# A change to a kernel

A Trainium2 kernel in raw Bass. Each change is traced through the code before it is run; then its result is given, and at the end why.

## The inputs

From the reference program:

~~~python
D_MODEL = 1024
BATCH = 1
SEQ = 1024
DEPTH = 1
N_MEM = 256
HEAD_DIM = 64
BLOCK = 128
WINDOW = 128
WIN_HEADS = 4
WIN_KV_HEADS = 2
DIFF_HEADS = 4
DIFF_QK_DIM = 64
DIFF_V_DIM = 2 * DIFF_QK_DIM
RWKV_HEADS = 4
RWKV_HEAD = 64
W_LORA = 64
A_LORA = 64
G_LORA = 128
X_HEADS = 4
X_HEAD_DIM = 128
D_FF = -(-8 * D_MODEL // (3 * 256)) * 256
RMS_EPS = 1e-6
GN_EPS = 64e-5
WIN_WIDTH = WIN_HEADS * HEAD_DIM
DIFF_WIDTH = DIFF_HEADS * DIFF_V_DIM
RWKV_WIDTH = RWKV_HEADS * RWKV_HEAD
MIX_WIDTH = WIN_WIDTH + DIFF_WIDTH + RWKV_WIDTH
RWKV_IN = 3 * RWKV_WIDTH + W_LORA + A_LORA + G_LORA
IN_SIZES = (WIN_WIDTH, WIN_KV_HEADS * HEAD_DIM, WIN_KV_HEADS * HEAD_DIM,
            2 * DIFF_HEADS * DIFF_QK_DIM, 2 * DIFF_HEADS * DIFF_QK_DIM, DIFF_WIDTH, RWKV_IN)
IN_WIDTH = sum(IN_SIZES)
RWKV_SIZES = (RWKV_WIDTH, RWKV_WIDTH, RWKV_WIDTH, W_LORA, A_LORA, G_LORA)
kernel_name = 'hybrid_parallel_heads_bidir_encoder'
f32 = jnp.float32
~~~

The reference program's inputs, by name, type and shape:

~~~text
x: float32 [1, 1024, 1024]
mem: float32 [1, 256, 1024]
norm_mix: float32 [1, 1024]
w_in: float32 [1, 1024, 3072]
win_sink: float32 [1, 4]
diff_lq1: float32 [1, 64]
diff_lk1: float32 [1, 64]
diff_lq2: float32 [1, 64]
diff_lk2: float32 [1, 64]
diff_subln: float32 [1, 128]
rwkv_conv: float32 [1, 3, 1024]
rwkv_w0: float32 [1, 2, 256]
rwkv_w_up: float32 [1, 2, 64, 256]
rwkv_a0: float32 [1, 2, 256]
rwkv_a_up: float32 [1, 2, 64, 256]
rwkv_g_up: float32 [1, 128, 256]
rwkv_k_k: float32 [1, 256]
rwkv_k_a: float32 [1, 256]
rwkv_r_k: float32 [1, 4, 64]
rwkv_ln_g: float32 [1, 256]
rwkv_ln_b: float32 [1, 256]
w_out: float32 [1, 1024, 1024]
norm_cross: float32 [1, 1024]
norm_mem: float32 [1024]
x_wq: float32 [1, 1024, 512]
x_wkv: float32 [1, 1024, 1024]
x_wo: float32 [1, 512, 1024]
norm_ffn: float32 [1, 1024]
ffn_w_gu: float32 [1, 1024, 5632]
ffn_w_down: float32 [1, 2816, 1024]
norm_final: float32 [1024]
~~~

## The kernel

This version passes the check below. Parts that the changes do not touch are left out, as marked.

~~~python
import math
from contextlib import ExitStack
import concourse.bass as bass
from concourse import mybir
F32 = mybir.dt.float32
F32R = mybir.dt.float32r
ALU = mybir.AluOpType
ACT = mybir.ActivationFunctionType
AX_X = mybir.AxisListType.X
P = 128
D = 1024
T = 1024
NT = T // P
# ... lines 14 to 23 left out
C = 64
NCH = T // C
LEVELS = [2, 4, 8, 16, 32]
E05 = math.exp(-0.5)
LAM_INIT = 0.8 - 0.6 * math.exp(-0.3 * 0)
FF_ITERS = DFF // PW
C_ID = 0
C_ONES = 128
# ... lines 32 to 37 left out
def build(nc, io):
    out = io["out"]
    ctx = ExitStack()
    with ctx:
        base = 16512
        def at(name, kib, shape, dt=F32):
            return nc.alloc_sbuf_tensor_at(name, [P] + list(shape), dt, offset=base + int(kib * 1024))
        arena_end = 207.8
        ctx.enter_context(nc.sbuf_tensor("arena", [P, int(arena_end * 256)], F32))
        WH = at("WH", 0, [NW, PK, PW], F32R)
# ... lines 48 to 55 stand in the diff
        HL = at("HL", 76, [KD, T], F32R)
        MIX = at("MIX", 108, [8, T])
        BQ = at("BQ", 140, [4, T])
        BK = at("BK", 156, [4, T])
        BV = at("BV", 172, [NT, 512])
# ... lines 61 to 63 left out
        E_ = at("E_", 124, [4, T])
        TAB = at("TAB", 188, [1920])
        AT_ = at("AT_", 195.5, [T])
        OB = at("OB", 199.5, [2, NT, 128])
        KST = at("KST", 0, [2, 2, T], F32R)
        QST = at("QST", 16, [2, 2, 2, 2 * P], F32R)
        CIN = at("CIN", 140, [8, T + 2])
        QW = at("QW", 173, [4, T], F32R)
        KW = at("KW", 189, [2, 2, T], F32R)
        AV = at("AV", 132, [NT, 128])
# ... lines 74 to 92 stand in the diff
                self.QQ = at(n + "QQ", b + 12, [2, 4, P])
                self.RH = at(n + "RH", b + 16, [4, 2, C])
                self.LT = at(n + "LT", b + 18, [4, P])
                self.XX = at(n + "XX", b + 20, [4, P])
                self.WU = at(n + "WU", b + 22, [4, 2, C])
                self.BT = at(n + "BT", 132 + 2 * i, [4, C])
# ... lines 99 to 108 stand in the diff
        AL = at("AL", 124, [4, T], F32R)
        XN2 = at("XN2", 172, [2, D])
        QC = at("QC", 180, [4, T])
        KM = at("KM", 196, [4, MEM])
        VM = at("VM", 200, [2, 512])
# ... lines 114 to 122 left out
        PS = ctx.enter_context(nc.psum_tensor("PS", [P, 8, 512], F32))
        def sem(name):
            return ctx.enter_context(nc.semaphore(name))
        ID = CN[:, C_ID:C_ID + 128]
        ONES = CN[:, C_ONES:C_ONES + 128]
        I64 = CN[:, C_I64:C_I64 + 64]
# ... lines 129 to 134 stand in the diff
        CO = SM[:, 80:96]
        HS, HR = SM[:, 96:104], SM[:, 104:112]
        WM, WSUM, WSNK, WR = (SM[:, c:c + 6] for c in (332, 338, 344, 350))
        CM, CL, CR = (SM[:, c:c + 8] for c in (356, 364, 372))
        MS, MR = SM[:, 268:270], SM[:, 270:272]
        FS, FR = SM[:, 272:280], SM[:, 280:288]
# ... lines 141 to 144 left out
        PTC_CONV, PTC_W0, PTC_A0, PTC_KK, PTC_KA, PTC_RK, PTC_LNG, PTC_LNB = 0, 24, 28, 32, 34, 36, 38, 40
        def col(i):
            return PT[:, i:i + 1]
        raw_full = [sem(f"raw_full{i}") for i in range(NRAW)]
        w_hi, w_lo, w_used = sem("w_hi"), sem("w_lo"), sem("w_used")
        consts_in, vecs_in, tab_in = sem("consts_in"), sem("vecs_in"), sem("tab_in")
# ... lines 151 to 155 left out
        def slab(w, c0, rows=D):
# ... lines 157 to 182 left out
        job_evac = sem("job_evac")
        NJ = len(proj_cols)
# ... lines 185 to 188 left out
        for kind, _ in jobs2:
# ... lines 190 to 194 left out
        for kind, _ in jobs2:
# ... lines 196 to 203 left out
        sq_done, hs_done, hstd, hn_done, ht_done, hm_evac = (sem(k) for k in ("sq_done", "hs_done", "hstd", "hn_done", "ht_done", "hm_evac"))
        lam_s, lam_e = sem("lam_s"), sem("lam_e")
        k_staged, q_staged = sem("k_staged"), sem("q_staged")
        wb_in, qw_lo, w_qk, w_nm, w_exp, w_p, w_tr, w_pt, w_pv, w_mix = (
            sem(k) for k in ("wb_in", "qw_lo", "w_qk", "w_nm", "w_exp", "w_p", "w_tr", "w_pt", "w_pv", "w_mix"))
        NWU = 2 * NT
# ... lines 210 to 213 left out
        pads, r_conv, r_vt, r_vte, r_sq, r_kn, r_std, r_act, r_kk = (
            sem(k) for k in ("pads", "r_conv", "r_vt", "r_vte", "r_sq", "r_kn", "r_std", "r_act", "r_kk"))
        r_z, r_sig, r_c, r_exp, r_pre, r_scm, r_eh = (sem(k) for k in ("r_z", "r_sig", "r_c", "r_exp", "r_pre", "r_scm", "r_eh"))
        g_pe, g_act, g_dve, g_pool = ([sem(f"{k}{i}") for i in range(2)] for k in ("g_pe", "g_act", "g_dve", "g_pool"))
        pad_zero, masks_in = sem("pad_zero"), sem("masks_in")
        pad_done = [sem("pad_done0"), sem("pad_done1")]
        c_mm, c_z, y_mm, y_add = sem("c_mm"), sem("c_z"), sem("y_mm"), sem("y_add")
        p_rk, p_mm, p_cen, p_sq, p_std, p_bon, p_y = (sem(k) for k in ("p_rk", "p_mm", "p_cen", "p_sq", "p_std", "p_bon", "p_y"))
# ... lines 222 to 226 left out
        NPR = NT // 2
        LV = len(LEVELS)
        G_PE, G_ACT, G_DVE, G_POOL = 8 + 2 * LV + 2, 3 + LV + 1, 5 + LV + 1, 1 + LV
# ... lines 230 to 235 left out
        def _(sp):
            def load(p):
                w, r0, c0 = pieces[p]
                if p >= NRAW:
                    sp.wait_ge(w_hi, p - NRAW + 1)
                    sp.wait_ge(w_lo, p - NRAW + 1)
                sp.dma_start(RAW[:, p % NRAW], w[r0:r0 + PK * P, c0:c0 + PW].rearrange("(k p) c -> p k c", p=P)
                             ).then_inc(raw_full[p % NRAW], 16)
            sp.dma_start(XT[:, 0], io["x"][0, 0:P, :]).then_inc(n1.full[0], 16)
            sp.dma_start(GB[:, :], io["norm_mix"][0:1, :].broadcast_to([P, D])).then_inc(gain_in["mix"], 16)
            sp.dma_start(CN[:, :], io["consts"]).then_inc(consts_in, 16)
            sp.dma_start(XT[:, 1], io["x"][0, P:2 * P, :]).then_inc(n1.full[1], 16)
            for p in range(NRAW):
                load(p)
            for tt in range(2, NT):
                sp.wait_ge(n1.xn, tt - 1)
                sp.dma_start(XT[:, tt % 2], io["x"][0, tt * P:(tt + 1) * P, :]).then_inc(n1.full[tt % 2], 16)
            for p in range(NRAW, 4 * NJ):
# ... lines 254 to 260 stand in the diff
            sp.wait_ge(mix_hi, 8)
            sp.dma_start(GBM[:, :], io["norm_mem"].rearrange("(a d) -> a d", a=1).broadcast_to([P, D])).then_inc(gain_in["mem"], 16)
            for tt in range(2):
                sp.dma_start(MX[:, tt], io["mem"][0, tt * P:(tt + 1) * P, :]).then_inc(nm.full[tt], 16)
            sp.dma_start(GBC[:, :], io["norm_cross"][0:1, :].broadcast_to([P, D])).then_inc(gain_in["cross"], 16)
            for p in range(4 * NJ + NRAW, N_LIN + NRAW):
                load(p)
            sp.wait_ge(c_lo, NT)
            sp.dma_start(GBF[:, :], io["norm_ffn"][0:1, :].broadcast_to([P, D])).then_inc(gain_in["ffn"], 16)
            sp.dma_start(GBL[:, :], io["norm_final"].rearrange("(a d) -> a d", a=1).broadcast_to([P, D])).then_inc(gain_in["final"], 16)
            for p in range(N_LIN + NRAW, len(pieces)):
                load(p)
            for tt in range(NT):
                sp.wait_ge(l_o, tt + 1)
                sp.dma_start(out[0, tt * P:(tt + 1) * P, :], FO[:, tt % 2]).then_inc(out_done[tt % 2], 16)
            for s in out_done:
                sp.wait_ge(s, 8 * NT)
        @block.gpsimd
        def _(pool):
            chain = [0]
            def link(ins):
                chain[0] += 1
                ins.then_inc(pool_chain, 1)
                pool.wait_ge(pool_chain, chain[0])
            pool.dma_start(VROWS[0:24, :], io["rwkv_conv"][0].rearrange("j (c p) -> (j c) p", p=P)).then_inc(vecs_in, 16)
            pool.dma_start(VROWS[24:28, :], io["rwkv_w0"][0].rearrange("d (c p) -> (d c) p", p=P)).then_inc(vecs_in, 16)
            pool.dma_start(VROWS[28:32, :], io["rwkv_a0"][0].rearrange("d (c p) -> (d c) p", p=P)).then_inc(vecs_in, 16)
            pool.dma_start(VROWS[32:34, :], io["rwkv_k_k"].rearrange("l (c p) -> (l c) p", p=P)).then_inc(vecs_in, 16)
            pool.dma_start(VROWS[34:36, :], io["rwkv_k_a"].rearrange("l (c p) -> (l c) p", p=P)).then_inc(vecs_in, 16)
# ... lines 290 to 297 stand in the diff
            for i, k in enumerate(("diff_lq1", "diff_lk1", "diff_lq2", "diff_lk2")):
                pool.dma_start(LQ[i], io[k].broadcast_to([P, 64])).then_inc(vecs_in, 16)
            def lo(p):
                pool.wait_ge(w_hi, p + 1)
                pool.tensor_tensor(WL[:, p % NW], RAW[:, p % NRAW], WH[:, p % NW].bitcast(F32), ALU.subtract).then_inc(w_lo, 1)
            for p in range(24):
                lo(p)
            pool.dma_start(TAB[:, :], io["dist"]).then_inc(tab_in, 16)
            pool.wait_ge(w_used, 24)
            pool.wait_ge(w_lo, 24)
            pool.wait_ge(job_evac, 24)
# ... lines 309 to 311 left out
            for h in range(4):
                if h >= 2:
                    pool.wait_ge(qk_done, 16 * (h - 1))
                for c in range(2):
                    same, other = slice(64 * c, 64 * c + 64), slice(64 - 64 * c, 128 - 64 * c)
                    ins = stage(KST[same, h % 2, c, :], KST[other, h % 2, c, :], BK[same, h, :])
                ins.then_inc(k_staged, 1)
                for g in range(4):
# ... lines 320 to 322 left out
                    for c in range(2):
                        same, other = slice(64 * c, 64 * c + 64), slice(64 - 64 * c, 128 - 64 * c)
                        src = BQ[same, h, 2 * P * g:2 * P * (g + 1)]
                        link(stage(QST[same, n % 2, 0, c, :], QST[same, n % 2, 1, c, :], src))
# ... lines 327 to 349 stand in the diff
                ins.then_inc(pad_zero, 1)
                lvl = C_LT[d]
                for m in range(NPR):
                    n = NPR * d + m
                    for i, sl in enumerate(slots):
                        pool.wait_ge(g_pe[i], G_PE * n)
                        pool.wait_ge(g_dve[i], G_DVE * n + 2)
# ... lines 357 to 359 left out
                        pool.tensor_tensor(qt, qt, ID.unsqueeze(1).broadcast_to([P, 4, P]), ALU.subtract).then_inc(g_pool[i], 1)
                        pool.tensor_tensor(sl.LT[:, :, :].rearrange("p u (c k) -> p u c k", c=2), sl.G[:, 0, :, 0, :].rearrange("p u (c k) -> p u c k", c=2),
                                           CN[:, lvl + 64:lvl + 128].unsqueeze(1).unsqueeze(1).broadcast_to([P, 4, 2, C]), ALU.mult).then_inc(g_pool[i], 1)
                    for l in range(1, LV):
                        for i, sl in enumerate(slots):
                            pool.wait_ge(g_pe[i], G_PE * n + 9 + 2 * (l - 1))
                            m0 = lvl + 64 * (l + 1)
                            pool.tensor_tensor(sl.LT[:, :, :].rearrange("p u (c k) -> p u c k", c=2), sl.G[:, 0, :, 0, :].rearrange("p u (c k) -> p u c k", c=2),
                                               CN[:, m0:m0 + 64].unsqueeze(1).unsqueeze(1).broadcast_to([P, 4, 2, C]), ALU.mult).then_inc(g_pool[i], 1)
# ... lines 369 to 373 left out
        def _(act):
            chain = [0]
            done_hi = [0]
            def link(ins):
                chain[0] += 1
                ins.then_inc(act_chain, 1)
                act.wait_ge(act_chain, chain[0])
# ... lines 381 to 407 left out
            def evac_proj(j):
# ... lines 409 to 411 left out
                for i in range(4):
                    ct, half = i // 2, i % 2
                    t0 = half * 512
# ... lines 415 to 426 left out
                    elif c0 == AQ0:
                        for hp in range(2):
                            rows = slice(64 * hp, 64 * hp + 64)
                            a = act.activation(QW[rows, 2 * ct + hp, t0:t0 + 512], bank[i][rows], ACT.Copy, scale=0.125)
                        a.then_inc(job_evac, 1)
                    elif i < 2:
                        t0 = i * 512
# ... lines 434 to 460 left out
            def d_evac(h):
                for b in range(2):
                    act.wait_ge(ht_done, 2 * h + b + 1)
                    act.activation(MIX[:, h, b * 512:b * 512 + 512], PS[:, 7, :], ACT.Copy).then_inc(hm_evac, 1)
            d_exp(0)
            d_exp(1)
            for u in range(32):
                h, qb = u // 8, u % 8
                for b in range(2):
# ... lines 470 to 472 left out
                    act.activation(AT_[:, b * 512:b * 512 + 512], PS[:, 4 + b, :], ACT.Copy).then_inc(at_evac, 1)
# ... lines 474 to 478 left out
                act.activation(OB[:, h % 2, qb, :], PS[:, 6, 0:128], ACT.Copy, scale=CO[:, 4 * (u % 2):4 * (u % 2) + 1]).then_inc(o_evac, 1)
# ... lines 480 to 485 left out
            d_square(3)
            d_std(3)
            d_evac(3)
            act.wait_ge(qk_done, 64)
# ... lines 490 to 495 stand in the diff
                for g in range(2):
                    c = 2 * (u % 3) + g
                    act.activation(WP_[:, u % 3, g, 0:nk * P], WP_[:, u % 3, g, 0:nk * P], ACT.Exp, bias=WM[:, c:c + 1], accum_out=WSUM[:, c:c + 1])
                snk = WSNK[:, 2 * (u % 3):2 * (u % 3) + 2]
                act.activation(snk, snk, ACT.Exp).then_inc(w_exp, 1)
            def w_out_evac(u):
                qb, kv, _, _ = window(u)
                act.wait_ge(w_pv, u + 1)
                act.activation(MIX[:, 4 + kv, qb * P:(qb + 1) * P], PS[:, 6 + u % 2, 0:P], ACT.Copy).then_inc(w_mix, 1)
            w_exps(0)
            w_exps(1)
            for u in range(NWU):
                _, _, _, nk = window(u)
# ... lines 509 to 513 left out
                a = act.activation(WT_[:, u % 2, 0:4, :], PS[:, 4, :].rearrange("p (k q) -> p k q", k=4), ACT.Copy)
                if nk == 3:
                    a = act.activation(WT_[:, u % 2, 4:6, :], PS[:, 5, 0:256].rearrange("p (k q) -> p k q", k=2), ACT.Copy)
                a.then_inc(w_pt, 1)
# ... lines 518 to 550 stand in the diff
                        rows = slice(64 * hp, 64 * hp + 64)
                        for kr in range(2):
                            a = act.activation(sl.PAD[rows, :, hp, kr, :].rearrange("p a (c k) -> p a c k", c=2), KR[rows, kr, :, 2 * t:2 * t + 2, :], ACT.Copy)
                    a.then_inc(pad_done[i], 1)
# ... lines 555 to 558 left out
                for m in range(NPR):
                    n = NPR * d + m
                    pe0 = G_PE * n
                    for i, sl in enumerate(slots):
                        act.wait_ge(g_pe[i], pe0 + 1)
                        act.activation(sl.RH[:, :, 0, :], PS[:, sl.bank + 3, 0:256].rearrange("p (u k) -> p u k", k=C), ACT.Copy)
                        act.activation(sl.BT[:, :, :], PS[:, sl.bank + 3, 256:512].rearrange("p (u k) -> p u k", k=C), ACT.Copy).then_inc(g_act[i], 1)
                    for i, sl in enumerate(slots):
                        act.wait_ge(g_pe[i], pe0 + 7)
                        act.activation(sl.KT[:, :, :], PS[:, sl.bank + 1, 0:256].rearrange("p (u k) -> p u k", k=C), ACT.Copy).then_inc(g_act[i], 1)
                        act.wait_ge(g_pe[i], pe0 + 8)
                        act.activation(sl.RH[:, :, 1, :], PS[:, sl.bank + 2, 0:256].rearrange("p (u k) -> p u k", k=C), ACT.Copy).then_inc(g_act[i], 1)
                    for l in range(LV):
                        for i, sl in enumerate(slots):
                            act.wait_ge(g_pe[i], pe0 + 9 + 2 * l)
                            act.activation(sl.XX[:, :, :].rearrange("p u k -> p (u k)"), PS[:, sl.bank + 3, :], ACT.Copy).then_inc(g_act[i], 1)
# ... lines 575 to 595 left out
            def evac2(j):
                kind, i = jobs2[j]
# ... lines 598 to 617 left out
            def c_exps(qb):
# ... lines 619 to 621 left out
                for h in range(4):
                    c = 4 * (qb % 2) + h
                    a = act.activation(CP[:, qb % 2, h * 256:h * 256 + 256], PS[:, 6 * (qb % 2) + h // 2, 256 * (h % 2):256 * (h % 2) + 256], ACT.Exp,
                                       bias=CM[:, c:c + 1], scale=sc, accum_out=CL[:, c:c + 1])
# ... lines 626 to 672 left out
        def _(dve):
            chain = [0]
            def link(ins):
                chain[0] += 1
                ins.then_inc(dve_chain, 1)
                dve.wait_ge(dve_chain, chain[0])
            TT, TS, STT = dve.tensor_tensor, dve.tensor_scalar, dve.scalar_tensor_tensor
            def norm(nn, src, dst, S, R, gb, gain, hdst, ldst):
                def scale(tt):
# ... lines 682 to 707 left out
            def d_max(u):
# ... lines 709 to 711 left out
                for i, c in enumerate((1, 0)):
# ... lines 713 to 718 left out
                    t0 = 896 - P * qb
                    ins = dve.tensor_tensor_reduce(E_[:, n % 4, :].rearrange("p (b c) -> p b c", c=512), PS[:, 2 * c:2 * c + 2, :],
# ... lines 721 to 725 left out
            def d_sums(h):
                dve.wait_ge(sq_done, h + 1)
                dve.tensor_reduce(HS, BQ[:, h, :].rearrange("p (t c) -> p t c", t=NT), AX_X, ALU.add).then_inc(hs_done, 1)
            def d_scale(h):
# ... lines 730 to 734 left out
                TT(BQ[:, h, :].rearrange("p (t c) -> p t c", t=NT), o, SUB.unsqueeze(1).broadcast_to([P, NT, 128]), ALU.mult).then_inc(hn_done, 1)
            d_max(0)
            d_max(1)
            for u in range(32):
# ... lines 739 to 745 left out
                STT(E_[:, e0, :], E_[:, e1, :], CO[:, k + 2:k + 3], E_[:, e0, :], ALU.mult, ALU.add).then_inc(comb_done, 1)
                if u + 2 < 32:
                    d_max(u + 2)
                if u % 8 == 1 and u > 8:
                    d_sums(u // 8 - 1)
                if u % 8 == 3 and u > 8:
# ... lines 752 to 764 stand in the diff
                    for hp in range(2):
# ... lines 766 to 772 stand in the diff
                dve.wait_ge(w_qk, u + 1)
                if u >= 3:
                    dve.wait_ge(w_tr, u - 2)
                for g in range(2):
                    ins = dve.tensor_tensor_reduce(WP_[:, u % 3, g, 0:n], PS[:, 2 * (u % 2) + g, 0:n], WB_[:, 2 * kv + g, off:off + n], 1.0, -3.0e38,
                                                   ALU.add, ALU.max, m[:, g:g + 1])
# ... lines 779 to 782 left out
                TS(m, m, -1.0, None, ALU.mult).then_inc(w_nm, 1)
            def w_norm(u):
                _, _, _, nk = window(u)
                c = slice(2 * (u % 3), 2 * (u % 3) + 2)
                dve.wait_ge(w_exp, u + 1)
                link(TT(WR[:, c], WSUM[:, c], WSNK[:, c], ALU.add))
# ... lines 789 to 848 stand in the diff
                    dve.wait_ge(masks_in, 16)
                order = list(range(NCH)) if d == 0 else list(range(NCH - 1, -1, -1))
                def chain_step(j):
                    dve.wait_ge(c_mm, (NCH - 2) * d + j)
                    for ct in range(2):
                        ins = STT(KR[:, 0, ct, order[j + 1], :], PS[:, 2, 64 * ct:64 * ct + 64], DD[:, 16 * ct + order[j]:16 * ct + order[j] + 1],
                                  BKt[:, 1, ct, order[j], :], ALU.mult, ALU.add)
                    ins.then_inc(c_z, 1)
                def chain_start(m):
                    for i in range(2):
                        dve.wait_ge(g_dve[i], G_DVE * (NPR * d + m + 1))
                    if m == 0:
                        dve.memset(KR[:, 0, :, order[0], :], 0.0)
                        dve.tensor_copy(KR[:, 0, :, order[1], :], BKt[:, 1, :, order[0], :]).then_inc(c_z, 1)
                def add_y(m):
                    dve.wait_ge(y_mm, NPR * d + m + 1)
                    y = YY[:, :, C * first_chunk(d, m):C * (first_chunk(d, m) + 4)]
                    TT(y, PS[:, 6, :].rearrange("p (a t) -> p a t", a=2), y, ALU.add).then_inc(y_add, 1)
                for m in range(NPR):
                    n = NPR * d + m
                    pe0 = G_PE * n
                    for i, sl in enumerate(slots):
                        for k in range(4):
                            dve.wait_ge(g_pe[i], pe0 + 2 + k)
                            kind, ct = k // 2, k % 2
# ... lines 874 to 898 left out
                    for i, sl in enumerate(slots):
                        t = tile_of(d, m, i)
                        dve.wait_ge(g_pe[i], pe0 + G_PE)
# ... lines 902 to 910 left out
                        if d == 0:
                            dve.tensor_copy(y, h).then_inc(g_dve[i], 1)
                        else:
                            TT(y, h, y, ALU.add).then_inc(g_dve[i], 1)
# ... lines 915 to 918 left out
            dve.wait_ge(y_add, 2 * NPR)
            for ct in range(2):
                ins = STT(CV[:, ct, :], CV[:, ct, :], col(PTC_RK + ct), KS[:, ct, :], ALU.mult, ALU.mult)
            ins.then_inc(p_rk, 1)
            def flat(t):
                return t.rearrange("p a (b c) -> p (a b) c", c=512)
# ... lines 925 to 931 stand in the diff
            link(TT(YY[:, :, :], YY[:, :, :], S2_[:, :, :], ALU.mult))
            for ct in range(2):
                ins = TS(YY[:, ct, :], YY[:, ct, :], col(PTC_LNG + ct), col(PTC_LNB + ct), ALU.mult, ALU.add)
            link(ins)
            dve.wait_ge(p_bon, 1)
            link(TT(YY[:, :, :], YY[:, :, :], S3_[:, :, :], ALU.add))
            dve.wait_ge(p_mm, 4)
            TT(flat(MIX[:, 6:8, :]), PS[:, 4:8, :], flat(YY[:, :, :]), ALU.mult).then_inc(p_y, 1)
            for k in range(8):
                src = (4, 5, 0, 1, 2, 3, 6, 7)[k]
                dve.wait_ge(mix_hi, k + 1)
                TT(HL[:, k, :], MIX[:, src, :], HH[:, k, :].bitcast(F32), ALU.subtract).then_inc(mix_lo, 1)
# ... lines 944 to 947 left out
            def add_x(j, i):
                dve.wait_ge(w_used, end2[j])
                for k in range(4):
                    xs = X[:, 2 * k:2 * k + 2, i * PW:(i + 1) * PW]
                    ins = TT(xs, PS[:, 4 * (j % 2) + k, :].rearrange("p (t c) -> p t c", t=2), xs, ALU.add)
                ins.then_inc(job2_dve, 1)
            dve.wait_ge(x_in, 16 * NT)
# ... lines 955 to 1011 left out
        def _(pe):
# ... lines 1013 to 1108 left out
            for u in range(32):
# ... lines 1110 to 1123 left out
                for kt in range(NT):
                    mm = pe.matmul(PS[:, 6, 0:P], AT_[:, kt * P:(kt + 1) * P], BV[:, kt, h * P:(h + 1) * P], start=(kt == 0), stop=(kt == NT - 1))
                mm.then_inc(pv_done, 1)
                if qb == 4 and h:
                    d_head(h - 1)
            d_head(3)
            pe.wait_ge(hm_evac, 8)
# ... lines 1131 to 1137 stand in the diff
                    pe.wait_ge(w_nm, u - 1)
                for g in range(2):
                    for part in range(2):
                        mm = pe.matmul(PS[:, 2 * (u % 2) + g, 0:nk * P], QW[:, 2 * kv + g, qb * P:(qb + 1) * P], KW[:, kv, part, first * P:(first + nk) * P],
                                       start=part == 0, stop=part == 1, skip_group_check=True)
                mm.then_inc(w_qk, 1)
            def w_values(u):
                qb, kv, first, nk = window(u)
                pe.wait_ge(w_pt, u + 1)
                if u >= 2:
                    pe.wait_ge(w_mix, u - 1)
# ... lines 1149 to 1155 left out
            for u in range(NWU):
                _, _, _, nk = window(u)
# ... lines 1158 to 1162 left out
                for g in range(2):
                    for k in range(nk):
                        i = nk * g + k
                        mm = pe.transpose(PS[:, 4 + i // 4, P * (i % 4):P * (i % 4) + P], WP_[:, u % 3, g, k * P:(k + 1) * P], ID)
                mm.then_inc(w_tr, 1)
                if u:
# ... lines 1169 to 1197 stand in the diff
                def chain_step(j):
                    pe.wait_ge(c_z, (NCH - 1) * d + j)
                    for ct in range(2):
                        for hp in range(2):
                            r = slice(64 * hp, 64 * hp + 64)
                            mm = mm1(PS[r, 2, 64 * ct:64 * ct + 64], BKt[r, 0, ct, order[j], :], KR[r, 0, ct, order[j], :])
# ... lines 1204 to 1212 left out
                for m in range(NPR):
# ... lines 1214 to 1217 left out
                    for i, sl in enumerate(slots):
                        t, b0 = tile_of(d, m, i), sl.bank
                        pe.wait_ge(g_act[i], ac0)
                        pe.wait_ge(g_dve[i], dv0)
# ... lines 1222 to 1226 left out
                        for k in range(4):
                            if k == 3:
                                pe.wait_ge(g_act[i], ac0 + 1)
                            kind, ct = k // 2, k % 2
# ... lines 1231 to 1267 left out
                    for i, sl in enumerate(slots):
                        pe.wait_ge(g_dve[i], dv0 + 5 + LV)
                        if m:
                            pe.wait_ge(*((c_z, (NCH - 1) * d + 4 * m) if i == 0 else (y_add, n)))
                        for u in range(4):
                            mm = mm1(PS[:, sl.bank + 2, P * u:P * u + P], sl.QQ[:, 1, u, :], sl.RH[:, u, :, :].rearrange("p b k -> p (b k)"))
                        mm.then_inc(g_pe[i], 1)
                    for i, sl in enumerate(slots):
                        t, b0 = tile_of(d, m, i), sl.bank
                        pe.wait_ge(g_act[i], ac0 + 4 + LV)
# ... lines 1278 to 1285 left out
                        for ct in range(2):
                            for step in range(3):
                                for hp in range(2):
# ... lines 1289 to 1291 left out
                                    elif step == 1:
                                        mm1(PS[o, b0 + 1, 256 + P * ct:256 + P * ct + P], VT[:, t, 64 * u:64 * u + 64], sl.G[:, 1, u, 1, :], stop=False)
                                    else:
                                        mm = mm1(PS[o, b0 + 1, 256 + P * ct:256 + P * ct + P], sl.WU[:, u, 1, :], sl.G[:, 0, u, 1, :], start=False)
                        mm.then_inc(g_pe[i], 1)
# ... lines 1297 to 1304 stand in the diff
            def head_sums(bank, src):
                for ct in range(2):
                    for half in range(2):
                        mm = pe.matmul(PS[:, bank + 2 * ct + half, :], ONES, src[:, ct, 512 * half:512 * half + 512], start=True, stop=True)
                mm.then_inc(p_mm, 1)
# ... lines 1310 to 1314 left out
            pe.wait_ge(p_bon, 1)
# ... lines 1316 to 1430 left out
def kernel(**inputs):
# ... lines 1432 to 1437 left out
    io = {k[3:]: nc.dram_tensor(k, v.shape, mybir.dt.from_np(v.dtype), kind="ExternalInput").ap() for k, v in arrays.items()}
    io["out"] = nc.dram_tensor("out_x", (1, T, D), F32, kind="ExternalOutput").ap()
# ... lines 1440 to 1442 left out
~~~

## The check

Each version is built for the chip and then run in the instruction-level simulator with its race detector on. The run must end, and the outputs must be finite and agree with the reference within bounds. A version can fail by a data race, a semaphore race, a deadlock, NaN or inf, wrong values, a read of memory that it has not written, or a refusal by the build. The simulator fills memory that was never written with NaN and refuses most reads of bytes that still belong to an earlier tile. The race detector takes semaphore waits and drains, with what follows from them, as order. Queue order serves between TensorE's matmuls and transposes, except in the row-tile case below; on another engine it does not order a compute instruction's write after an earlier compute instruction's read, whatever the distance. It also counts as data races, when nothing orders them, two engines on one PSUM bank and 32-partition quadrant, reads included; two matmuls from different row tiles of one tiling mode into one bank and quadrant; and two Pool instructions in which different Q7 cores both read or both write the same 16 partitions, the cores being counted from each operand's start partition. A wait on an engine's compute instruction covers its earlier compute instructions. Most reads of SBUF or PSUM bytes last written under another tensor's name are refused, padding included.

## Change 1, to the kernel above

~~~diff
--- before.py
+++ after.py
@@ -48,8 +48,8 @@
         WL = at("WL", 12, [NW, PK, PW], F32R)
         RAW = at("RAW", 24, [NRAW, PK, PW])
         CN = at("CN", 30, [C_LEN])
-        WA = at("WA", 35.25, [2, 256])
-        GU = at("GU", 37.25, [256])
+        WA = at("WA", 35.25, [2, 2, 256])
+        GU = at("GU", 39.25, [256])
         BC = at("BC", 38.25, [1024])
         SM = at("SM", 42.25, [432])
         HH = at("HH", 44, [KD, T], F32R)
@@ -74,19 +74,20 @@
         WP_ = at("WP_", 44, [3, 2, 384])
         WT_ = at("WT_", 53, [2, 6, 128])
         WB_ = at("WB_", 59, [4, 384])
-        CV = at("CV", 44, [8, T])
+        CV = CIN[:, :, 2:T + 2]
+        TMP = at("TMP", 136, [T])
         KK = at("KK", 76, [2, T])
         YY = at("YY", 84, [2, T])
         VT = at("VT", 92, [NT, 2 * P])
         KS = at("KS", 100, [2, T])
-        KR = at("KR", 140, [2, 2, NCH, C])
-        BKt = at("BKt", 156, [2, 2, NCH, C])
-        S1_ = at("S1_", 172, [2, T])
-        S2_ = at("S2_", 180, [2, T])
-        S3_ = at("S3_", 188, [2, T])
+        KR = at("KR", 44, [2, 2, NCH, C])
+        BKt = at("BKt", 60, [2, 2, NCH, C])
+        S1_ = at("S1_", 0, [2, T])
+        S2_ = at("S2_", 8, [2, T])
+        S3_ = at("S3_", 16, [2, T])
         class Slot:
             def __init__(self, i):
-                b, n = 172 * i, f"s{i}_"
+                b, n = 172.25 * i, f"s{i}_"
                 self.bank = 4 * i
                 self.G = at(n + "G", b, [2, 4, 2, P])
                 self.PAD = at(n + "PAD", b + 8, [2, 2, 2, P])
@@ -99,10 +100,8 @@
                 self.KT = at(n + "KT", 133 + 2 * i, [4, C])
         slots = [Slot(0), Slot(1)]
         MK = at("MK", 204, [2, MK_LEN])
-        EH = at("EH", 202, [32])
-        DD = at("DD", 202.25, [32])
-        HT = at("HT", 202.5, [32])
-        SCM = at("SCM", 196, [T])
+        KDN = at("KDN", 172.25, [2, T])
+        SCM = at("SCM", 136, [T])
         FO = at("FO", 180, [2, D])
         X = at("X", 140, [NT, D])
         AH = at("AH", 108, [4, T], F32R)
@@ -129,6 +128,7 @@
         SUB, SINK = BC[:, 512:640], BC[:, 640:644]
         LQ = [BC[:, 648 + 64 * i:712 + 64 * i] for i in range(4)]
         SS, RS = SM[:, 0:8], SM[:, 8:16]
+        EH, DD, HT = (SM[:, c:c + 32] for c in (112, 144, 176))
         LAM = SM[:, 16:20]
         MM, NM, LL = SM[:, 20:24], SM[:, 24:28], SM[:, 28:32]
         PT = SM[:, 32:74]
@@ -254,7 +254,7 @@
                 load(p)
             for p in range(4 * NJ, 4 * NJ + NRAW):
                 load(p)
-            sp.wait_ge(y_add, 8)
+            sp.wait_ge(p_y, 1)
             for tt in range(NT):
                 sp.dma_start(X[:, tt], io["x"][0, tt * P:(tt + 1) * P, :]).then_inc(x_in, 16)
             sp.wait_ge(mix_lo, 8)
@@ -290,8 +290,9 @@
             pool.dma_start(VROWS[36:38, :], io["rwkv_r_k"][0].rearrange("(c h) p -> c (h p)", h=2)).then_inc(vecs_in, 16)
             pool.dma_start(VROWS[38:40, :], io["rwkv_ln_g"].rearrange("l (c p) -> (l c) p", p=P)).then_inc(vecs_in, 16)
             pool.dma_start(VROWS[40:42, :], io["rwkv_ln_b"].rearrange("l (c p) -> (l c) p", p=P)).then_inc(vecs_in, 16)
-            pool.dma_start(WA[0:64], io["rwkv_w_up"][0].rearrange("d l c -> l d c")).then_inc(vecs_in, 16)
-            pool.dma_start(WA[64:128], io["rwkv_a_up"][0].rearrange("d l c -> l d c")).then_inc(vecs_in, 16)
+            link(pool.memset(WA[:, :, :, :], 0.0))
+            pool.dma_start(WA[0:64, :, 0], io["rwkv_w_up"][0].rearrange("d l c -> l d c")).then_inc(vecs_in, 16)
+            pool.dma_start(WA[64:128, :, 1], io["rwkv_a_up"][0].rearrange("d l c -> l d c")).then_inc(vecs_in, 16)
             pool.dma_start(GU[:, :], io["rwkv_g_up"][0]).then_inc(vecs_in, 16)
             pool.dma_start(SUB, io["diff_subln"].broadcast_to([P, 128])).then_inc(vecs_in, 16)
             pool.dma_start(SINK, io["win_sink"].broadcast_to([P, 4])).then_inc(vecs_in, 16)
@@ -327,23 +328,22 @@
                         for part in range(2):
                             ins = pool.tensor_copy(QST[other, n % 2, part, c, :], QST[same, n % 2, part, c, :].bitcast(F32))
                     ins.then_inc(q_staged, 1)
-            for p in range(24, 4 * NJ):
+            for p in range(24, 28):
+                lo(p)
+            pool.wait_ge(hm_evac, 8)
+            pool.memset(CIN[:, :, 0:1], 0.0)
+            pool.memset(CIN[:, :, T + 1:T + 2], 0.0).then_inc(pads, 1)
+            for p in range(28, 4 * NJ):
                 lo(p)
             pool.wait_ge(w_used, 4 * NJ)
             pool.dma_start(WB_[:, :, :], io["win_bias"].rearrange("p (h k) -> p h k", h=4)).then_inc(wb_in, 16)
-            pool.memset(CIN[:, :, 0:1], 0.0)
-            pool.memset(CIN[:, :, T + 1:T + 2], 0.0).then_inc(pads, 1)
+            pool.wait_ge(r_conv, 8)
+            link(pool.memset(SCM[:, :], 1.0))
+            pool.memset(SCM[:, 0:T:C], 0.0).then_inc(r_scm, 1)
             for d in range(2):
                 if d == 0:
                     pool.wait_ge(w_mix, NWU)
                     pool.dma_start(MK[:, :, :], io["masks"].rearrange("p (d k) -> p d k", d=2)).then_inc(masks_in, 16)
-                else:
-                    for i in range(2):
-                        pool.wait_ge(g_act[i], G_ACT * NPR)
-                        pool.wait_ge(g_pe[i], G_PE * NPR)
-                        pool.wait_ge(g_dve[i], G_DVE * NPR)
-                link(pool.memset(SCM[:, :], 1.0))
-                pool.memset(SCM[:, 0:T:C], 0.0).then_inc(r_scm, 1)
                 pool.wait_ge(r_pre, d + 1)
                 for sl in slots:
                     ins = pool.memset(sl.PAD[:, :, :, :, :], 0.0)
@@ -490,6 +490,25 @@
             for j in range(6, NJ):
                 hi(min(4 * j + 10, 4 * NJ))
                 evac_proj(j)
+                if j == NJ - 2:
+                    act.wait_ge(r_conv, 7)
+                    act.activation(CV[0:64, 6, :], CV[0:64, 6, :], ACT.Tanh).then_inc(r_act, 1)
+                    act.wait_ge(r_conv, 8)
+                    act.activation(CV[:, 7, :], CV[:, 7, :], ACT.Sigmoid).then_inc(r_act, 1)
+            def r_sigmoids(d):
+                for kind, dst, vec in ((0, S1_, PTC_W0), (1, S3_, PTC_A0)):
+                    for ct in range(2):
+                        act.wait_ge(r_z, 4 * d + 2 * kind + ct + 1)
+                        act.activation(dst[:, ct, :].rearrange("p (b c) -> p b c", c=512), PS[:, 3 * ct:3 * ct + 2, :], ACT.Sigmoid,
+                                       bias=col(vec + 2 * d + ct)).then_inc(r_sig, 1)
+            act.wait_ge(r_sq, 1)
+            act.activation(S2_[:, :, :], KK[:, :, :], ACT.Square).then_inc(r_act, 1)
+            r_sigmoids(0)
+            for b in range(4):
+                act.wait_ge(r_vt, b + 1)
+                act.activation(VT[:, 2 * b:2 * b + 2, :], PS[:, b, :].rearrange("p (t c) -> p t c", t=2), ACT.Copy).then_inc(r_vte, 1)
+            act.wait_ge(r_kn, 1)
+            act.activation(S2_[:, :, :].rearrange("p a (b c) -> p (a b) c", c=512), PS[:, 4:8, :], ACT.Sqrt).then_inc(r_std, 1)
             def w_exps(u):
                 _, _, _, nk = window(u)
                 act.wait_ge(w_nm, u + 1)
@@ -518,33 +537,21 @@
                 if u:
                     w_out_evac(u - 1)
             w_out_evac(NWU - 1)
-            act.wait_ge(r_conv, 1)
-            for b in range(4):
-                act.wait_ge(r_vt, b + 1)
-                act.activation(VT[:, 2 * b:2 * b + 2, :], PS[:, b, :].rearrange("p (t c) -> p t c", t=2), ACT.Copy).then_inc(r_vte, 1)
-            act.wait_ge(r_sq, 1)
-            act.activation(S1_[:, :, :], KK[:, :, :], ACT.Square).then_inc(r_act, 1)
-            act.activation(CV[0:64, 6, :], CV[0:64, 6, :], ACT.Tanh).then_inc(r_act, 1)
-            act.activation(CV[:, 7, :], CV[:, 7, :], ACT.Sigmoid).then_inc(r_act, 1)
-            act.wait_ge(r_kn, 1)
-            act.activation(S2_[:, :, :].rearrange("p a (b c) -> p (a b) c", c=512), PS[:, 4:8, :], ACT.Sqrt).then_inc(r_std, 1)
             for d in range(2):
-                act.wait_ge(r_z, d + 1)
-                if d == 0:
-                    act.wait_ge(r_kk, 1)
-                for ct in range(2):
-                    act.activation(S1_[:, ct, :].rearrange("p (b c) -> p b c", c=512), PS[:, 2 * ct:2 * ct + 2, :], ACT.Sigmoid, bias=col(PTC_W0 + 2 * d + ct))
-                for ct in range(2):
-                    a = act.activation(S3_[:, ct, :].rearrange("p (b c) -> p b c", c=512), PS[:, 4 + 2 * ct:6 + 2 * ct, :], ACT.Sigmoid, bias=col(PTC_A0 + 2 * d + ct))
-                a.then_inc(r_sig, 1)
+                if d:
+                    for i in range(2):
+                        act.wait_ge(g_pe[i], G_PE * NPR)
+                        act.wait_ge(g_dve[i], G_DVE * NPR)
+                    r_sigmoids(1)
+                    act.wait_ge(y_add, NPR)
                 act.wait_ge(r_c, d + 1)
                 c1, cx = ((S2_, 1.0), (S1_, 1.0)) if d == 0 else ((S1_, -1.0), (S2_, -1.0))
                 def v4(t):
                     return t[:, :, :].rearrange("p a (c k) -> p (a c) k", k=C)
-                act.activation(KR[:, 1].rearrange("p a c k -> p (a c) k"), v4(c1[0]), ACT.Exp, scale=c1[1])
-                act.activation(BKt[:, 0].rearrange("p a c k -> p (a c) k"), v4(c1[0]), ACT.Exp, scale=-c1[1])
-                act.activation(KR[:, 0].rearrange("p a c k -> p (a c) k"), v4(cx[0]), ACT.Exp, scale=cx[1])
-                act.activation(EH[:, :], HT[:, :], ACT.Exp).then_inc(r_exp, 1)
+                act.activation(BKt[:, 0].rearrange("p a c k -> p (a c) k"), v4(c1[0]), ACT.Exp, scale=-c1[1]).then_inc(r_exp, 1)
+                act.activation(KR[:, 1].rearrange("p a c k -> p (a c) k"), v4(c1[0]), ACT.Exp, scale=c1[1]).then_inc(r_exp, 1)
+                act.activation(KR[:, 0].rearrange("p a c k -> p (a c) k"), v4(cx[0]), ACT.Exp, scale=cx[1]).then_inc(r_exp, 1)
+                act.activation(EH, HT, ACT.Exp).then_inc(r_exp, 1)
                 def pad(i, m):
                     sl, t = slots[i], tile_of(d, m, i)
                     for hp in range(2):
@@ -752,13 +759,21 @@
                     d_scale(u // 8 - 1)
             d_sums(3)
             d_scale(3)
+            dve.wait_ge(pads, 1)
+            for c in range(8):
+                dve.wait_ge(job_evac, 4 * (6 + c // 2 + 1))
+                link(TS(TMP[:, :], CIN[:, c, 0:T], col(PTC_CONV + c), None, ALU.mult))
+                link(STT(TMP[:, :], CIN[:, c, 1:T + 1], col(PTC_CONV + 8 + c), TMP[:, :], ALU.mult, ALU.add))
+                STT(CV[:, c, :], CV[:, c, :], col(PTC_CONV + 16 + c), TMP[:, :], ALU.mult, ALU.add).then_inc(r_conv, 1)
+                dve.wait_ge(r_conv, c + 1)
             dve.wait_ge(job_evac, 4 * (NJ - 1))
             for ct in range(2):
                 for half in range(2):
                     for hp in range(2):
                         rows, other, t = slice(64 * hp, 64 * hp + 64), slice(64 - 64 * hp, 128 - 64 * hp), slice(512 * half, 512 * half + 512)
-                        STT(QW[other, 2 * ct + hp, t], PS[rows, 4 * ((NJ - 2) % 2) + 2 * ct + half, :], 0.125, QW[rows, 2 * ct + hp, t].bitcast(F32),
+                        ins = STT(QW[other, 2 * ct + hp, t], PS[rows, 4 * ((NJ - 2) % 2) + 2 * ct + half, :], 0.125, QW[rows, 2 * ct + hp, t].bitcast(F32),
                             ALU.mult, ALU.subtract)
+            ins.then_inc(qw_lo, 1)
             dve.wait_ge(job_evac, 4 * (NJ - 1) + 2)
             for half in range(2):
                 for kv in range(2):
@@ -766,7 +781,48 @@
                         rows, t = slice(64 * kv, 64 * kv + 64), slice(512 * half, 512 * half + 512)
                         ins = TT(KW[64 * hp:64 * hp + 64, kv, 1, t], PS[rows, 4 * ((NJ - 1) % 2) + half, :], KW[rows, kv, 0, t].bitcast(F32), ALU.subtract)
             ins.then_inc(qw_lo, 1)
+            dve.wait_ge(job_evac, 4 * NJ)
+            for ct in range(2):
+                ins = TS(KK[:, ct, :], CV[:, 2 + ct, :], col(PTC_KK + ct), None, ALU.mult)
+            ins.then_inc(r_sq, 1)
             dve.wait_ge(wb_in, 16)
+            def ch(t):
+                return t.rearrange("p (c k) -> p c k", k=C)
+            def r_kk_steps():
+                dve.wait_ge(r_std, 1)
+                for ct in range(2):
+                    link(TS(S2_[:, ct, :], S2_[:, ct, :], 1e-12, None, ALU.max))
+                    link(dve.reciprocal(S2_[:, ct, :], S2_[:, ct, :]))
+                    yield
+                    link(TT(KK[:, ct, :], KK[:, ct, :], S2_[:, ct, :], ALU.mult))
+                    yield
+            def r_decay_steps(d):
+                if d == 0:
+                    dve.wait_ge(r_scm, 1)
+                for ct in range(2):
+                    dve.wait_ge(r_sig, 4 * d + ct + 1)
+                    link(TS(S1_[:, ct, :], S1_[:, ct, :], -E05, None, ALU.mult))
+                    link(dve.tensor_tensor_scan(S2_[:, ct, :], SCM[:, :], S1_[:, ct, :], 0.0, ALU.mult, ALU.add))
+                    yield
+                    h = HT[:, 16 * ct:16 * ct + 16]
+                    link(TS(h, S2_[:, ct, C - 1:T:C], 0.5, None, ALU.mult))
+                    link(TT(ch(S2_[:, ct, :]), ch(S2_[:, ct, :]), h.unsqueeze(2).broadcast_to([P, NCH, C]), ALU.subtract))
+                    yield
+                    ins = TT(S1_[:, ct, :], S2_[:, ct, :], S1_[:, ct, :], ALU.subtract)
+                    if ct == 0:
+                        yield
+                ins.then_inc(r_c, 1)
+                yield
+                kd = KDN if d else KS
+                for ct in range(2):
+                    dve.wait_ge(r_sig, 4 * d + 3 + ct)
+                    link(TS(kd[:, ct, :], S3_[:, ct, :], -1.0, col(PTC_KA + ct), ALU.add, ALU.mult))
+                    link(STT(kd[:, ct, :], kd[:, ct, :], 1.0, CV[:, 2 + ct, :], ALU.add, ALU.mult))
+                    yield
+                    link(TT(S3_[:, ct, :], S3_[:, ct, :], KK[:, ct, :], ALU.mult))
+                    yield
+                if d:
+                    link(TT(KS[:, :, :], KS[:, :, :], KDN[:, :, :], ALU.add))
             def w_max(u):
                 _, kv, first, nk = window(u)
                 off, n, m = (first - (u // 2 - 1)) * P, nk * P, WM[:, 2 * (u % 3):2 * (u % 3) + 2]
@@ -789,60 +845,43 @@
                 link(dve.reciprocal(WR[:, c], WR[:, c]))
                 pr = WP_[:, u % 3, :, 0:nk * P]
                 TT(pr, pr, WR[:, c].unsqueeze(2).broadcast_to([P, 2, nk * P]), ALU.mult).then_inc(w_p, 1)
+            steps = [r_kk_steps(), r_decay_steps(0)]
+            def prepare():
+                while steps:
+                    try:
+                        return next(steps[0])
+                    except StopIteration:
+                        steps.pop(0)
             w_max(0)
             w_max(1)
             w_norm(0)
             for u in range(NWU):
+                prepare()
                 if u + 2 < NWU:
                     w_max(u + 2)
                 if u + 1 < NWU:
                     w_norm(u + 1)
-            dve.wait_ge(w_mix, NWU)
-            dve.wait_ge(pads, 1)
-            dve.wait_ge(job_evac, 4 * NJ)
-            for c in (4, 5, 2, 3, 6, 7, 0, 1):
-                link(TS(CV[:, c, :], CIN[:, c, 0:T], col(PTC_CONV + c), None, ALU.mult))
-                link(STT(CV[:, c, :], CIN[:, c, 1:T + 1], col(PTC_CONV + 8 + c), CV[:, c, :], ALU.mult, ALU.add))
-                ins = STT(CV[:, c, :], CIN[:, c, 2:T + 2], col(PTC_CONV + 16 + c), CV[:, c, :], ALU.mult, ALU.add)
-            ins.then_inc(r_conv, 1)
-            dve.wait_ge(r_conv, 1)
-            for ct in range(2):
-                ins = TS(KK[:, ct, :], CV[:, 2 + ct, :], col(PTC_KK + ct), None, ALU.mult)
-            ins.then_inc(r_sq, 1)
-            dve.wait_ge(r_std, 1)
-            link(TS(S2_[:, :, :], S2_[:, :, :], 1e-12, None, ALU.max))
-            link(dve.reciprocal(S2_[:, :, :], S2_[:, :, :]))
-            TT(KK[:, :, :], KK[:, :, :], S2_[:, :, :], ALU.mult).then_inc(r_kk, 1)
-            def ch(t):
-                return t[:, :, :].rearrange("p a (c k) -> p (a c) k", k=C)
+            while steps:
+                prepare()
             def slot(t, i):
-                return t[:, i].rearrange("p a c k -> p (a c) k")
+                return t[:, i]
+            def by_chunk(t):
+                return t.rearrange("p a (c k) -> p a c k", k=C)
             for d in range(2):
-                dve.wait_ge(r_sig, d + 1)
-                link(TS(S1_[:, :, :], S1_[:, :, :], -E05, None, ALU.mult))
-                dve.wait_ge(r_scm, d + 1)
-                for ct in range(2):
-                    ins = dve.tensor_tensor_scan(S2_[:, ct, :], SCM[:, :], S1_[:, ct, :], 0.0, ALU.mult, ALU.add)
-                link(ins)
-                link(TS(HT[:, :], S2_[:, :, C - 1:T:C].rearrange("p a c -> p (a c)"), 0.5, None, ALU.mult))
-                link(TT(ch(S2_), ch(S2_), HT[:, :].unsqueeze(2).broadcast_to([P, 32, C]), ALU.subtract))
-                TT(S1_[:, :, :], S2_[:, :, :], S1_[:, :, :], ALU.subtract).then_inc(r_c, 1)
-                dve.wait_ge(r_exp, d + 1)
-                for ct in range(2):
-                    ins = TS(S2_[:, ct, :], S3_[:, ct, :], -1.0, col(PTC_KA + ct), ALU.add, ALU.mult)
-                link(ins)
-                link(STT(S2_[:, :, :], S2_[:, :, :], 1.0, CV[:, 2:4, :], ALU.add, ALU.mult))
-                if d == 0:
-                    dve.tensor_copy(KS[:, :, :], S2_[:, :, :])
-                else:
-                    TT(KS[:, :, :], KS[:, :, :], S2_[:, :, :], ALU.add)
-                TT(slot(BKt, 1), ch(S2_), slot(BKt, 0), ALU.mult)
-                link(TT(S3_[:, :, :], S3_[:, :, :], KK[:, :, :], ALU.mult))
-                TT(slot(BKt, 0), ch(S3_), slot(BKt, 0), ALU.mult)
-                TT(slot(KR, 1), slot(KR, 1), CV[:, 0:2, :].rearrange("p a (c k) -> p (a c) k", k=C), ALU.mult)
-                TT(slot(KR, 0), slot(KR, 0), ch(KK), ALU.mult)
-                link(dve.memset(DD[:, :], 0.0))
-                e2, d2 = EH[:, :].rearrange("p (a c) -> p a c", a=2), DD[:, :].rearrange("p (a c) -> p a c", a=2)
+                if d:
+                    for _ in r_decay_steps(1):
+                        pass
+                kd = KDN if d else KS
+                dve.wait_ge(r_exp, 4 * d + 1)
+                TT(slot(BKt, 1), by_chunk(kd[:, :, :]), slot(BKt, 0), ALU.mult)
+                link(TT(slot(BKt, 0), by_chunk(S3_[:, :, :]), slot(BKt, 0), ALU.mult))
+                dve.wait_ge(r_exp, 4 * d + 2)
+                TT(slot(KR, 1), slot(KR, 1), by_chunk(CV[:, 0:2, :]), ALU.mult)
+                dve.wait_ge(r_exp, 4 * d + 3)
+                TT(slot(KR, 0), slot(KR, 0), by_chunk(KK[:, :, :]), ALU.mult)
+                dve.wait_ge(r_exp, 4 * d + 4)
+                link(dve.memset(DD, 0.0))
+                e2, d2 = EH.rearrange("p (a c) -> p a c", a=2), DD.rearrange("p (a c) -> p a c", a=2)
                 dst = d2[:, :, 0:15] if d == 0 else d2[:, :, 1:16]
                 TT(dst, e2[:, :, 0:15], e2[:, :, 1:16], ALU.mult).then_inc(r_pre, 1)
                 if d == 0:
@@ -925,7 +964,9 @@
             dve.wait_ge(p_mm, 1)
             STT(flat(YY[:, :, :]), PS[:, 0:4, :], -1.0 / C, flat(YY[:, :, :]), ALU.mult, ALU.add).then_inc(p_cen, 1)
             dve.wait_ge(p_mm, 2)
-            TT(flat(S3_[:, :, :]), PS[:, 4:8, :], flat(CV[:, 4:6, :]), ALU.mult).then_inc(p_bon, 1)
+            for ct in range(2):
+                ins = TT(S3_[:, ct, :].rearrange("p (b c) -> p b c", c=512), PS[:, 4 + 2 * ct:6 + 2 * ct, :], CV[:, 4 + ct, :].rearrange("p (b c) -> p b c", c=512), ALU.mult)
+            ins.then_inc(p_bon, 1)
             dve.wait_ge(p_std, 1)
             link(dve.reciprocal(S2_[:, :, :], S2_[:, :, :]))
             dve.wait_ge(p_cen, 1)
@@ -1131,7 +1172,30 @@
             for j in range(6, NJ):
                 proj(j)
             pe.wait_ge(job_evac, 4 * NJ)
-            pe.wait_ge(qw_lo, 1)
+            def r_inputs(d, k):
+                kind, ct = k // 2, k % 2
+                for half in range(2):
+                    mm = pe.matmul(PS[:, 3 * ct + half, :], WA[:, d, kind, P * ct:P * ct + P], CV[:, 6, 512 * half:512 * half + 512], start=True, stop=True)
+                mm.then_inc(r_z, 1)
+            pe.wait_ge(qw_lo, 2)
+            pe.wait_ge(job_evac, 4 * NJ)
+            pe.wait_ge(r_act, 2)
+            for k in range(4):
+                if k >= 2:
+                    pe.wait_ge(r_sig, k - 1)
+                r_inputs(0, k)
+            pe.wait_ge(r_sig, 4)
+            for tt in range(NT):
+                for ct in range(2):
+                    mm = pe.transpose(PS[:, tt // 2, 256 * (tt % 2) + P * ct:256 * (tt % 2) + P * ct + P], CV[:, 4 + ct, tt * P:(tt + 1) * P], ID)
+                if tt % 2:
+                    mm.then_inc(r_vt, 1)
+            pe.wait_ge(r_act, 3)
+            for ct in range(2):
+                for half in range(2):
+                    mm = pe.matmul(PS[:, 4 + 2 * ct + half, :], ONES, S2_[:, ct, 512 * half:512 * half + 512], start=True, stop=True)
+            mm.then_inc(r_kn, 1)
+            pe.wait_ge(r_vte, 4)
             def w_scores(u):
                 qb, kv, first, nk = window(u)
                 if u >= 2:
@@ -1169,29 +1233,9 @@
                     w_values(u - 1)
             w_values(NWU - 1)
             pe.wait_ge(w_mix, NWU)
-            pe.wait_ge(r_conv, 1)
-            for tt in range(NT):
-                for ct in range(2):
-                    mm = pe.transpose(PS[:, tt // 2, 256 * (tt % 2) + P * ct:256 * (tt % 2) + P * ct + P], CV[:, 4 + ct, tt * P:(tt + 1) * P], ID)
-                if tt % 2:
-                    mm.then_inc(r_vt, 1)
-            pe.wait_ge(r_act, 1)
-            for ct in range(2):
-                for half in range(2):
-                    mm = pe.matmul(PS[:, 4 + 2 * ct + half, :], ONES, S1_[:, ct, 512 * half:512 * half + 512], start=True, stop=True)
-            mm.then_inc(r_kn, 1)
-            pe.wait_ge(r_act, 3)
-            pe.wait_ge(r_vte, 4)
-            pe.wait_ge(r_kk, 1)
             for d in range(2):
-                for ct in range(2):
-                    for half in range(2):
-                        t0 = 512 * half
-                        pe.matmul(PS[:, 2 * ct + half, :], WA[0:64, d, P * ct:P * ct + P], CV[0:64, 6, t0:t0 + 512], start=True, stop=True)
-                        mm = pe.matmul(PS[:, 4 + 2 * ct + half, :], WA[64:128, d, P * ct:P * ct + P], CV[64:128, 6, t0:t0 + 512], start=True, stop=True)
-                mm.then_inc(r_z, 1)
                 pe.wait_ge(r_pre, d + 1)
-                pe.wait_ge(r_exp, d + 1)
+                pe.wait_ge(r_exp, 4 * d + 3)
                 order = list(range(NCH)) if d == 0 else list(range(NCH - 1, -1, -1))
                 def mm1(dst, lhsT, rhs, start=True, stop=True):
                     return pe.matmul(dst, lhsT, rhs, start=start, stop=stop, skip_group_check=True)
@@ -1297,8 +1341,15 @@
                 for i in range(2):
                     pe.wait_ge(g_act[i], G_ACT * NPR * (d + 1))
                     pe.wait_ge(g_dve[i], G_DVE * NPR * (d + 1))
-                for j in range(4 * (NPR - 1), NCH - 1):
+                for k, j in enumerate(range(4 * (NPR - 1), NCH - 1)):
+                    if d == 0:
+                        if k >= 2:
+                            pe.wait_ge(r_sig, 4 + k - 1)
+                        r_inputs(1, k)
                     chain_step(j)
+                if d == 0:
+                    pe.wait_ge(r_sig, 4 + 2)
+                    r_inputs(1, 3)
                 pe.wait_ge(c_z, (NCH - 1) * (d + 1))
                 state_out(NPR - 1)
                 pe.wait_ge(y_add, NPR * (d + 1))
~~~

### Trace

1. Hunks in order.
- Layout: WA is 35.25..39.25 KiB, GU 39.25..40.25, and BC stays at 38.25. CV becomes a view of CIN, and TMP sits at 136.
- KR moves to 44, BKt to 60, S1_/S2_/S3_ to 0/8/16, slot 1 to 172.25, KDN to 172.25 and SCM to 136. EH/DD/HT go into SM[112:208].
- SP: the X load waits `p_y` 1 instead of `y_add` 8.
- Pool: a linked zero fill of WA; CIN pads after `hm_evac` 8; SCM is filled once, after `r_conv` 8.
- ACT: the RWKV preparation moves ahead of the window heads; `r_sig` counts 4 per direction and `r_exp` counts 4 per direction.
- DVE: convolution through TMP; `qw_lo` counts 2; generators `r_kk_steps` and `r_decay_steps` are interleaved with the window loop; the section forming BKt and KR is rewritten.
- PE: `r_inputs(d, k)` uses banks 0,1 or 3,4; direction 1's inputs interleave with the last chain steps.

2. WA/GU/BC. WA holds 1024 floats, 4096 bytes, ending at 39.25; GU ends at 40.25. BC's printed uses begin at column 512, byte offset 38.25 + 2 = 40.25 KiB. They touch without overlap. Any other uses of BC[0:512] and SM[112:208] would stand in left-out lines, where VROWS's address stands. The zero fill is `link(pool.memset(WA...))`, so both WA DMAs issue after it completes. Zero rows make the K=128 matmul equal to the old K=64 one: kind 0 sees rows 0-63, kind 1 rows 64-127.

3. Pads and convolution. CIN is 8 x 1026 x 4 = 32832 bytes, 140..172.0625, below QW at 173 and slot 1 at 172.25. Could a pad land on live BQ, BK or BV? `pool.wait_ge(hm_evac, 8)` follows the last differential head. Trip c=0 waits job_evac 28, c=3 waits 32, c=7 waits 40. TMP is written, linked, updated, linked, then read with CV in place. The next trip rewrites TMP only after `dve.wait_ge(r_conv, c + 1)`, which closes that write after read.

4. Could ACT stall at j = NJ-2? RWKV occupies jobs 6..9 and NJ = 12. `r_conv` 7 needs job_evac 40, which ACT gave after job 9; `r_conv` 8 needs the same. Pool's lo(24..27) precedes the pads, and ACT reaches hm_evac 8 before that projection loop. No cycle appears.

5. PSUM before the window heads. DVE reads job 10's banks 0..3 and job 11's banks 4,5, then raises `qw_lo` to 2, for which PE waits. r_inputs k=0 takes banks 0,1; k=1 takes 3,4; k=2 waits r_sig 1, k=3 waits r_sig 2. VT transposes into 0..3 wait r_sig 4. The ones matmuls use 4..7, bank 4 being freed by the same wait. Score matmuls reuse 0..3 after r_vte 4. Window transposes reuse 4,5, though PE has no direct `r_std` wait: DVE's w_p follows ACT's w_exp, which follows the Sqrt, so the chain orders them.

6. S1_/S2_/S3_ at 0..24 replace WH/WL bytes. DVE raises r_sq after job_evac 4*NJ, so all projection reads are over before ACT writes S2_. KR and BKt at 44..76 overlap WP_, WT_ and WB_; ACT reaches the exponentials after `w_out_evac(NWU - 1)`, whose w_pv is 16. WB_'s readers are covered by w_nm. Ordered.

7. Generators. r_kk_steps yields 4 times. r_decay_steps(0) yields 5 times in the scan part, once after r_c and 4 times for the kd part, so 14 in total against 16 trips. Inside, `link` stands between each producer and consumer: the S2_ scan after the linked KK product; the S3_ product after the linked TS that read S3_. The unlinked S1_[0] write is covered by r_c on the later instruction. SCM is written after TMP's last read because Pool waits r_conv 8.

8. The rewritten section of DVE, d=0. The old order was `TT(slot(BKt, 1), ch(S2_), slot(BKt, 0), ALU.mult)`, then `link(TT(S3_...))`, then `TT(slot(BKt, 0), ch(S3_), slot(BKt, 0), ALU.mult)`. That link, a wait on dve_chain, sat between the read of BKt[0] and its overwrite. The S3_ product has moved into the generator, and its link went with it.

9. The new order is `dve.wait_ge(r_exp, 4 * d + 1)`, `TT(slot(BKt, 1), by_chunk(kd[:, :, :]), slot(BKt, 0), ALU.mult)`, `link(TT(slot(BKt, 0), by_chunk(S3_[:, :, :]), slot(BKt, 0), ALU.mult))`. The first reads BKt[:, 0], 60..68 KiB on all 128 partitions; the second writes exactly those bytes. Is anything between them? r_exp 1 is met before the first; the link's wait comes after the second. The first has no increment and no drain follows it. The second's inputs are already linked and bring no wait.

10. Could Vector queue order serve? The check grants it only between TensorE instructions, and says a write after an earlier read on another engine is unordered. The Trainium skill's Vector page describes a pipeline flush between operations, yet warns it is not a data fence and that a next op not held may start earlier. Here every operand starts in quadrant 0, so nothing holds the second. The pair is therefore an unordered write after read, at d=0 and again at d=1.

11. KR: KR[1] and KR[0] are separate halves, each updated in place after r_exp 2 and 3. DD's memset is linked before its use. No second conflict.

12. Direction 1. ACT waits g_pe and g_dve of both slots before S1_/S3_ overwrite slot 0, and DVE's KDN over slot 1's G follows r_sig. KR and BKt are rewritten after y_add 4. r_inputs(1) takes banks 0,1,3,4 beside the chain's bank 2, after g_act and g_dve waits. X at 140 overlays CV only after p_y, which follows p_mm 4 and p_bon. These close.

13. Weighing: the only fault found is step 9's, on every schedule, since no instruction separates the two products. Values would probably still be right on a queue running in order, but the detector should report BKt[0] as written with an unordered earlier read. The forecast is a data race on Vector, first in direction 0.

Verdict before the run: it fails with a data race (chance of passing: 17 in 100).

### Result

The version passed the check.

## Why change 1 passed

A near version read memory that it had not written, or went out of bounds:

~~~text
RuntimeError: Attempt to read data for sbuf tensor CIN_72 (id: 30) accessed memory that's potentially conflicting with
  - s1_G_98 (line 44, 
~~~

From that version to this one:

~~~diff
--- before.py
+++ after.py
@@ -88,5 +88,5 @@
         class Slot:
             def __init__(self, i):
-                b, n = 172 * i, f"s{i}_"
+                b, n = 172.25 * i, f"s{i}_"
                 self.bank = 4 * i
                 self.G = at(n + "G", b, [2, 4, 2, P])
@@ -101,5 +101,5 @@
         slots = [Slot(0), Slot(1)]
         MK = at("MK", 204, [2, MK_LEN])
-        KDN = at("KDN", 172, [2, T])
+        KDN = at("KDN", 172.25, [2, T])
         SCM = at("SCM", 136, [T])
         FO = at("FO", 180, [2, D])
~~~

The layout is where this change could most easily have broken. `CV = CIN[:, :, 2:T + 2]` keeps the convolved rows inside CIN, which holds 8 × 1026 × 4 = 32832 bytes per partition, 140 to 172.0625 KiB. The last 64 bytes, the final 16 tokens of `CV[:, 7, :]`, lie above 172 KiB.

`b, n = 172.25 * i, f"s{i}_"` and `KDN = at("KDN", 172.25, [2, T])` start past that end. With 172, `s1_G` took those bytes while row 7 was still needed. The near run refused a read of CIN as "potentially conflicting" with `s1_G`; which instruction read is not printed, likely a late use of the gate row. The deciding rule is the checker's: most reads of SBUF or PSUM bytes last written under another tensor's name are refused.

The Vector pair blamed in the trace drew no report, although no wait separates the two products. The likely reason is that the second product itself reads `slot(BKt, 0)` before writing it, so its read stands as the engine's latest; no run shows this. It also sits awkwardly with the check's wording on a write after an earlier read. The Trainium skill gives Vector a strict FIFO queue, and both fp32 products walk the same elements in one order. Chip behaviour is not run.

The trace in hindsight. Step 13 went wrong, and step 9, whose statements are true, left out what mattered. Step 9 quoted `link(TT(slot(BKt, 0), by_chunk(S3_[:, :, :]), slot(BKt, 0), ALU.mult))` and noted only the write. The same line names `slot(BKt, 0)` as an input, so the writer reads exactly those bytes after the first product has read them. Step 10 applied the check's sentence on a write after an earlier read, and step 13 then took the pair for a certain report, as though this were a write with no read of its own, and called it a fault "on every schedule". The printed operands showed the difference, though they do not prove how the detector uses it.

The count of missing links in step 8 was right; that link had stood there in the earlier kernel. Step 3 had already met the place the near run broke: 172.0625 below 172.25. It closed that in half a line, and step 13 did not weigh it as the riskiest placement. The other counts, such as 14 yields against 16 trips, hold.

To carry over. When a tensor becomes a view of a padded parent and so lives longer, add the parent's padding in bytes and compare its end with every buffer that is live beside it. Before calling a same-engine write after read a certain report, check whether the writing instruction also reads those bytes in place.
